# A change to a kernel

A Trainium2 kernel in raw Bass. Each change is traced through the code before it is run; then its result is given, and at the end why.

## The inputs

From the reference program:

~~~python
D_MODEL = 1024
BATCH = 1
SEQ = 512
DEPTH = 1
D_MIX = 2 * D_MODEL
D_POOL = D_MIX // 2
D_MLSTM = D_MIX - D_POOL
POOL_WINDOWS = (2, 4, 8, 16)
N_POOL_GROUPS = len(POOL_WINDOWS)
POOL_GROUP_DIM = D_POOL // N_POOL_GROUPS
N_HEADS = 4
HEAD_DIM = D_MLSTM // N_HEADS
QKV_BLOCK = 4
N_QKV_BLOCKS = D_MLSTM // QKV_BLOCK
CONV_WIDTH = 5
CHUNK = 128
N_DIRS = 2
EPS = 1e-6
NEG_INF = -1e30
DEPTH_2 = 2
N_MIXERS = 2
HEAD_DIM_2 = 64
ROPE_THETA = 10000.0
NORM_EPS = 1e-6
NSA_HEADS = 16
NSA_KV_HEADS = 4
CMP_LEN = 32
CMP_STRIDE = 16
CMP_HIDDEN = 256
SLC_LEN = 64
SLC_TOPK = 16
WIN_LEN = 512
FORCE_BONUS = 1e4
SLC_Q_CHUNK = 16
NSA_IN_DIM = NSA_HEADS * HEAD_DIM_2 + 6 * NSA_KV_HEADS * HEAD_DIM_2 + 3 * NSA_HEADS
SWA_HEADS = 16
SWA_KV_HEADS = 2
SWA_WINDOW = 128
SWA_IN_DIM = SWA_HEADS * HEAD_DIM_2 + 2 * SWA_KV_HEADS * HEAD_DIM_2
Q_BLOCK = 128
D_FF = 2816
CONV_WIDTH_2 = 3
N_A = (DEPTH_2 + 1) // 2
N_B = DEPTH_2 // 2
_drawn_inputs = setup_inputs
def setup_inputs(seed=0):
    out = dict(first_inputs(seed))
    for name, value in second_inputs(seed + 1).items():
        if name != "x":
            out[name + "_2"] = value
    return out
def setup_inputs(seed=0):
    import zlib
    import numpy as np
    out = dict(_drawn_inputs(seed))
    spreads = {}
    factors = {'conv_b': 3.187,
     'nsa_cmp_pe_2': 6.799,
     'nsa_gate_b_2': 3.787,
     'swa_b_qkv_2': 2.982,
     'swa_sinks_2': 59.28,
     'swa_b_o_2': 23.921,
     'ffn_conv_b_2': 3.977,
     'norm_mix_2': 6.056,
     'norm_ffn_2': 2.712,
     'norm_final_2': 7.768}
    for name, (base, spread) in spreads.items():
        noise = np.random.default_rng([zlib.crc32(name.encode()), seed]).standard_normal(out[name].shape)
        drawn = base * np.exp(spread * noise) if base else spread * noise
        out[name] = __import__('jax').numpy.asarray(drawn.astype(out[name].dtype))
    for name, factor in factors.items():
        out[name] = (out[name] * factor).astype(out[name].dtype)
    return out
~~~

## The kernel

This version passes the check below. Parts that the changes do not touch are left out, as marked.

~~~python
from contextlib import ExitStack
import numpy as np
import concourse.bass as bass
from concourse import mybir
F32 = mybir.dt.float32
F32R = mybir.dt.float32r
BF16 = mybir.dt.bfloat16
ALU = mybir.AluOpType
ACT = mybir.ActivationFunctionType
AX = mybir.AxisListType
P = 128
S = 512
NT = S // P
D = 1024
KT = D // P
EPS = 1e-6
HEADS = 4
HD = 256
WINDOWS = (2, 4, 8, 16)
TAPS = 5
UPAD = 2
US = S + 2 * UPAD
HQ = 16
DH = 64
NG = 4
CMP = 31
CP = 32
CLEN = 32
FF = 2816
FT = FF // P
FTAPS = 3
RAW = 4
SPL = 2
STAGES = [("in", 32), ("wo_pool", 8), ("wo_m", 8), ("nsa", 21), ("nsa_o", 8), ("gu0", 2 * FT),
          ("down0", FT), ("swa", 10), ("swa_o", 8), ("gu1", 2 * FT), ("down1", FT)]
W0, T0, _w, _t = {}, {}, 0, 0
for _name, _n in STAGES:
    W0[_name], T0[_name] = _w, _t
    _w += _n
    _t += 0 if _name.startswith("down") else _n
NW = _w
XST = [("in", 8), ("wo_pool", 8), ("wo_m", 8), ("nsa", 8), ("nsa_o", 8), ("gu0", 8), ("down0", FT),
       ("swa", 8), ("swa_o", 8), ("gu1", 8), ("down1", FT)]
X0, _x = {}, 0
for _name, _n in XST:
    X0[_name] = _x
    _x += _n
COLS, _c = {}, 0
for _name, _n in [("g_in", 8), ("g_out", 8), ("pool_scale", 8), ("conv_w", 40), ("conv_b", 8), ("mh", 8),
                  ("skip", 8), ("b_gates", 1), ("g_mix0", 8), ("g_mix1", 8), ("g_ffn0", 8), ("g_ffn1", 8),
                  ("g_fin", 8), ("b_q", 8), ("b_k", 1), ("b_v", 1), ("b_o", 8), ("fcw0", 3 * FT), ("fcw1", 3 * FT),
                  ("fcb0", FT), ("fcb1", FT), ("pe_k", 32), ("pe_v", 32)]:
    COLS[_name] = _c
    _c += _n
NCOL = _c
NROW = 64
POOL_TILES = [(2,), (3,), (4, 5), (6, 7)]
NSA_UNITS = [(c, 1 if i >= 2 else 2, m, i) for i in range(NT) for c in range(0, 8, 1 if i >= 2 else 2) for m in range(2)]
SWA_UNITS = [(c, 2, 0, i) for i in range(NT) for c in range(0, 8, 2)]
def key_tiles(i, swa):
    return range(max(i - 1, 0), i + 1) if swa else range(i + 1)
OUT_DVE = 5
OUT_ORDER = [(0, "dve"), (5, "pool"), (1, "dve"), (2, "dve"), (6, "pool"), (3, "dve"), (4, "dve"), (7, "pool")]
class Steps:
    def __init__(self, eng, sem):
        self.eng, self.sem, self.n, self.off = eng, sem, 0, 0
    def mark(self, ins):
        ins.then_inc(self.sem, 1)
        self.n += 1
        return self.n
    def wait(self, n=None):
        self.eng.wait_ge(self.sem, self.off + (self.n if n is None else n))
def build(nc, a):
    with ExitStack() as ctx:
        def sb(name, shape, dt=F32):
            return ctx.enter_context(nc.sbuf_tensor("sb_" + name, shape, dt))
        def sem(name):
            return ctx.enter_context(nc.semaphore(name))
        R = sb("resid", [P, KT, S])
        XH = sb("x_hi", [P, KT, S], F32R)
        XL = sb("x_lo", [P, KT, S], F32R)
        raw = sb("raw", [P, RAW, KT, P])
        WH = sb("w_hi", [P, SPL, KT, P], F32R)
        WL = sb("w_lo", [P, SPL, KT, P], F32R)
# ... lines 85 to 93 left out
        PS = ctx.enter_context(nc.psum_tensor("ps", [P, 8, S], F32))
        NA = 30712
        arena = sb("arena", [P, NA])
        def col(name, k=0):
            return cols[:, COLS[name] + k:COLS[name] + k + 1]
        def carve(at, *shape):
            n = int(np.prod(shape))
            v = arena[:, at:at + n]
            if len(shape) == 2:
                v = v.rearrange("p (a b) -> p a b", b=shape[1])
            if len(shape) == 3:
                v = v.rearrange("p (a b c) -> p a b c", b=shape[1], c=shape[2])
            if len(shape) == 4:
                v = v.rearrange("p (a b c d) -> p a b c d", b=shape[1], c=shape[2], d=shape[3])
            return v
# ... lines 109 to 111 left out
        U = carve(o_u, KT, US)
        H = carve(o_u, NT, 1024)
        MZ = carve(o_mz, KT, S)
        px = [carve(o_mz + 544 * i, 544) for i in range(3)]
        C = carve(o_c, KT, S)
        Q1, K1 = carve(o_q, KT, S), carve(o_k, KT, S)
        pooled, SZ = Q1, K1
# ... lines 119 to 121 left out
        BD = [carve(o_b + 1024 * i, KT, 32, 4) for i in range(3)]
        wgm = carve(o_b + 3072, 24, 16)
        PW = [carve(o_b, 1280), carve(o_b + 1280, 1280)]
        WD = carve(o_b + 2560, 2, NT, P)
        WE = carve(o_b + 3584, 2, S)
        NM = carve(o_nm, S)
        ACOL = carve(o_nm + S, 8, DH)
# ... lines 129 to 136 left out
        SQ, RMS = carve(0, 2, S), carve(1024, S)
# ... lines 138 to 140 left out
        QN = carve(o + 2048, KT, S)
        KC, VC = carve(o + 6144, 2, S), carve(o + 7168, 2, S)
        KS, KW = carve(o + 8192, 2, S), carve(o + 9216, 2, S)
        VS, VW = carve(o + 10240, NT, NG, 65), carve(o + 11280, NT, NG, 65)
        VN = 96
# ... lines 146 to 149 left out
        OA = carve(o1, NT, 8, 2, DH)
        XB = [carve(o1 + 8192 + 2048 * i, 16, NG, CP) for i in range(2)]
        PE_ = carve(o1 + 8192, 2, 2, S)
        PT_ = carve(o1 + 10240, 2, 2, S)
        o2 = o1 + 12288
        CW2 = carve(o2, 2, 2, P)
        HID = [carve(o2 + 512 + 256 * i, 2, NG, CP) for i in range(2)]
        HIDR = carve(o2 + 1024, NG, 2, 2 * CP)
        BDK = carve(o2 + 1536, 2, P)
        BDV = carve(o2 + 1792, 2, 4, DH)
        RS1 = carve(o2 + 2304, S)
        TS, TM = carve(o2 + 3200, S), carve(o2 + 3712, S)
        GT = carve(o2 + 4224, NT, 48)
        SX = [carve(o1 + 8192 + 512 * i, HQ, CP) for i in range(2)]
        PTC = [carve(o1 + 10240 + 512 * i, 4, P) for i in range(2)]
        assert o2 + 4416 <= NA
        MID = carve(o, FT, S)
        AP_ = carve(o + 11264, 2, S + 2)
        CV = carve(o + 12292, 2, S)
        SA = carve(o + 13316, 2, S)
        TU = carve(o + 14340, 2, S)
        SQ6 = [CV[:, 0], CV[:, 1], SA[:, 0], SA[:, 1]]
        TB = KW
# ... lines 173 to 191 left out
        freed = sem("freed")
# ... lines 193 to 204 left out
        conv_ready, c_ready, mz_raw, mz_ready = sem("conv_ready"), sem("c_ready"), sem("mz_raw"), sem("mz_ready")
        pooled_ready, sz_ready, pool_mm, yp_ready = sem("pooled_ready"), sem("sz_ready"), sem("pool_mm"), sem("yp_ready")
# ... lines 207 to 219 left out
        xb_ready, hid_mm, hid_ready, cmp_mm, cmp_ready = (
            sem(x) for x in ("xb_ready", "hid_mm", "hid_ready", "cmp_mm", "cmp_ready"))
# ... lines 222 to 229 left out
        block = ctx.enter_context(nc.Block())
        def psum(bank, n=S):
            return PS[:, bank, 0:n]
        def xst(name):
            return X0[name]
        @block.sync
        def _(sp):
            for w in range(NW):
                if w >= RAW:
                    sp.wait_ge(tile_split, w - RAW + 1)
                sp.dma_start(raw[:, w % RAW], a["w"][w]).then_inc(raw_in[w % RAW], 16)
                if w == 0:
                    for k in range(KT):
                        sp.dma_start(R[:, k, :], a["x"][:, k, :]).then_inc(x_in[k], 16)
            for k, ready in OUT_ORDER:
                sp.wait_ge(*((out_d, k + 1) if ready == "dve" else (out_p, k - OUT_DVE + 1)))
                sp.dma_start(a["out"][:, k, :], R[:, k, :]).then_inc(out_done, 16)
            sp.wait_ge(out_done, 16 * KT)
        @block.gpsimd
        def _(pool):
            nc.gpsimd.memset(ones[:], 1.0).then_inc(zero_set, 1)
            nc.gpsimd.memset(eps, EPS).then_inc(zero_set, 1)
            for w in range(NW):
# ... lines 253 to 255 left out
                if w == W0["wo_m"] + 1:
                    for j in range(KT):
                        pool.wait_ge(yc_ready, j + 1)
                        pool.wait_ge(mz_ready, j + 1)
                        nc.gpsimd.tensor_tensor(MZ[:, j], C[:, j], MZ[:, j], ALU.mult).then_inc(ym_ready, 1)
            pool.wait_ge(rstd_ready, 7)
            for k in range(OUT_DVE, KT):
# ... lines 263 to 265 left out
        def _(act):
            step = Steps(act, act_step)
            act.dma_start(cols[:], a["cols"]).then_inc(cols_in, 16)
            def constants():
                for dst, name in ((wqkv, "wqkv"), (bdm, "bdm"), (poolw, "pool_w"),
                                  (invc, "invc"), (wg, "wg"), (ident[:], "ident"), (rows[:], "rows"),
                                  (masks32, "masks"), (cmask32, "cmask"),
                                  (place_w[0:16], "place")):
                    act.dma_start(dst, a[name]).then_inc(consts_in, 16)
            def high(w):
                if w >= NW:
                    return
                act.wait_ge(raw_in[w % RAW], 16 * (w // RAW + 1))
                if w >= SPL:
                    act.wait_ge(tile_used, w - SPL + 1)
                nc.scalar.copy(WH[:, w % SPL], raw[:, w % RAW]).then_inc(hi_made, 1)
            def square(q, k, ready=None):
                if ready:
                    act.wait_ge(*ready(k))
                if k == 0 and q:
                    act.wait_ge(rstd_ready, q)
                if k >= 3:
                    act.wait_ge(sq_acc, 7 * q + k - 2)
                nc.scalar.activation(SQ[:, k % 2] if k else RMS, R[:, k], ACT.Square).then_inc(sq_ready, 1)
            def times_gain(ready, gain, used=0):
                if used:
                    act.wait_ge(tile_used, used)
                for k in range(KT):
                    act.wait_ge(*ready(k))
                    nc.scalar.mul(XH[:, k], R[:, k], col(gain, k)).then_inc(xh_ready, 1)
            def root(q, bank=7):
                nc.scalar.activation(warm, eps, ACT.Sqrt)
                act.wait_ge(sq_sum, q + 1)
                nc.scalar.activation(RMS, psum(bank), ACT.Sqrt, scale=1.0 / D, bias=eps).then_inc(std_ready, 1)
            act.wait_ge(cols_in, 16)
            high(0)
            times_gain(lambda k: (x_in[k], 16), "g_in")
            high(1)
            for k in range(KT):
                square(0, k)
            act.wait_ge(zero_set, 2)
            constants()
            high(2)
            root(0)
            for j in range(1, 32):
                high(j + 2)
                if 2 <= j < 2 + KT:
                    act.wait_ge(conv_ready, j - 1)
                    nc.scalar.activation(C[:, j - 2], C[:, j - 2], ACT.Silu).then_inc(c_ready, 1)
                if 17 <= j < 17 + KT:
                    act.wait_ge(freed, j)
                    nc.scalar.activation(SZ[:, j - 17], SZ[:, j - 17], ACT.Silu).then_inc(sz_ready, 1)
                if 25 <= j:
                    act.wait_ge(freed, j)
                    nc.scalar.activation(MZ[:, j - 25], MZ[:, j - 25], ACT.Silu).then_inc(mz_ready, 1)
            act.wait_ge(freed, 32)
            nc.scalar.activation(MZ[:, 7], MZ[:, 7], ACT.Silu).then_inc(mz_ready, 1)
            act.wait_ge(tile_used, W0["wo_pool"])
            for k in range(KT):
                act.wait_ge(yp_ready, k + 1)
                nc.scalar.copy(XH[:, k], SZ[:, k]).then_inc(xh_ready, 1)
            act.wait_ge(xl_ready, X0["wo_pool"] + KT)
            for j in range(KT):
                act.wait_ge(q_mm, 2 * j + 1)
                nc.scalar.copy(Q1[:, j], psum(2)).then_inc(q_out, 1)
                act.wait_ge(q_mm, 2 * j + 2)
# ... lines 332 to 347 left out
            def forward_out(h, i):
                n = NT * h + i
                act.wait_ge(den_ready, n + 1)
                nc.scalar.activation(H[:, i, HD * h:HD * (h + 1)], PS[:, 0, 0:HD], ACT.Copy, scale=dn[:, 2:3]
                                     ).then_inc(fwd_out, 1)
# ... lines 353 to 385 left out
            for k in range(KT):
                act.wait_ge(ym_ready, k + 1)
                nc.scalar.copy(XH[:, k], MZ[:, k]).then_inc(xh_ready, 1)
            act.wait_ge(xl_ready, X0["wo_m"] + KT)
            for dst, name in ((cs, "cos"), (sn, "sin"), (CW1[0], "cmp_w1k"), (CW1[1], "cmp_w1v"), (CW2, "cmp_w2")):
# ... lines 391 to 393 left out
            def two_squares(k):
                act.wait_ge(freed, T0["wo_m"] + k + 1)
                if k >= 2:
                    act.wait_ge(sq_acc, 7 + 2 * (k - 1))
                nc.scalar.activation(SQ[:, 0] if k else RMS, R[:, k], ACT.Square).then_inc(sq_ready, 1)
                nc.scalar.activation(SQ[:, 1] if k else rstd[:], R[:, k], ACT.Square, scale=col("g_out", k)
                                     ).then_inc(sq_ready, 1)
# ... lines 401 to 424 left out
            def c_exp(i):
                act.wait_ge(cs_arg, i + 1)
                nc.scalar.activation(SX[i % 2], SX[i % 2], ACT.Exp).then_inc(cs_exp, 1)
            def c_tout(i):
                act.wait_ge(cs_t, i + 1)
                if i >= 2:
                    act.wait_ge(cs_o, 2 * (i - 1))
                nc.scalar.copy(PTC[i % 2], psum(6).rearrange("p (g t) -> p g t", g=NG)).then_inc(cs_tout, 1)
            def c_out(i):
                for gp in range(2):
                    act.wait_ge(cs_o, 2 * i + gp + 1)
                    nc.scalar.copy(OA[:, i, 4 * gp:4 * gp + 4].rearrange("p c a d -> p (c a d)"), psum(4 + gp)
                                   ).then_inc(cs_out, 1)
            def values_out(n):
                act.wait_ge(tok_t, n + 2)
                g = 2 * (n % 2)
                nc.scalar.copy((VS, VW)[n // 2][:, :, g:g + 2, 0:DH], psum(7).rearrange("p (t g d) -> p t g d", t=NT, d=DH)
                               ).then_inc(tok_out, 1)
# ... lines 443 to 461 left out
            def attention(units, v0, swa):
                def exps(v):
                    c, pairs, m, i = units[v - v0]
                    n = P * len(key_tiles(i, swa))
                    act.wait_ge(nmax, v + 1)
                    if v >= 2:
                        act.wait_ge(pt_mm, v - 1)
                    if swa:
                        act.wait_ge(qb_raw, v - v0 + 1)
                        nc.scalar.activation(esk[:, v % 4], ske[:, v % 4], ACT.Exp)
                    for hh in range(2):
                        for r in range(pairs):
                            ins = nc.scalar.activation(PE_[:, v % 2, hh, n * r:n * (r + 1)],
                                                       PS[:, 2 + 2 * (v % 2) + hh, n * r:n * (r + 1)], ACT.Exp,
                                                       bias=nmr[:, v % 4, hh, r:r + 1])
                    ins.then_inc(p_exp, 1)
                def evac(v):
                    c, pairs, m, i = units[v - v0]
                    n = P * pairs * len(key_tiles(i, swa))
                    act.wait_ge(pt_mm, v + 1)
                    if v >= 2:
                        act.wait_ge(o_mm, v - 1)
                    nc.scalar.copy(PT_[:, v % 2, 1, 0:n], psum(7, n)).then_inc(pt_a, 1)
                last = v0 + len(units)
                exps(v0)
                for v in range(v0, last):
                    if v + 1 < last:
                        exps(v + 1)
                    evac(v)
            def attention_out(stage, n0):
                act.wait_ge(tile_used, W0[stage])
                for c in range(KT):
                    act.wait_ge(oa_mm, n0 + c + 1)
                    nc.scalar.copy(XH[:, c], psum(2 + c % 6)).then_inc(xh_ready, 1)
            def residual_squares(stage, q):
                done = lambda k: (freed, T0[stage] + k + 1)
                for k in range(KT - 1):
                    high(W0[stage] + k + 2)
                    square(q, k, done)
            def ffn(layer, q):
                w0, wd = W0[f"gu{layer}"], W0[f"down{layer}"]
                high(w0 + 1)
                square(q, KT - 1)
                high(w0 + 2)
                root(q)
                for f in range(FT):
                    if f > 0:
                        high(w0 + 2 * f + 2)
                    act.wait_ge(ff_conv, layer * FT + f + 1)
                    nc.scalar.activation(SA[:, f % 2], CV[:, f % 2], ACT.Silu).then_inc(ff_silu, 1)
                    high(w0 + 2 * f + 3)
                def hidden_high(f):
                    act.wait_ge(mid_ready, layer * FT + f + 1)
                    nc.scalar.copy(XH[:, f % 4], MID[:, f]).then_inc(xh_ready, 1)
                act.wait_ge(tile_used, wd)
                for f in range(4):
                    hidden_high(f)
                for f in range(FT):
                    high(wd + f + 2)
                    if f + 4 < FT:
                        act.wait_ge(tile_used, wd + f + 1)
# ... lines 523 to 525 left out
            residual_squares("nsa_o", 3)
            times_gain(lambda k: (freed, T0["nsa_o"] + k + 1), "g_ffn0", W0["gu0"])
            ffn(0, 3)
            act.wait_ge(tile_used, W0["down0"] + FT - 1)
            for dst, name in ((cs, "cos"), (sn, "sin")):
                act.dma_start(dst, a[name]).then_inc(consts_in, 16)
            times_gain(lambda k: (down_added, k + 1), "g_mix1", W0["swa"])
            for k in range(KT):
                square(4, k)
            high(W0["swa"] + 2)
            root(4)
            for j in range(10):
                if j > 0:
                    high(W0["swa"] + j + 2)
                act.wait_ge(freed, T0["swa"] + j + 1)
                b = TB[:, j % 2]
                bias = col("b_k") if j == 0 else col("b_q", j - 1) if j < 9 else col("b_v")
                nc.scalar.activation(b, b, ACT.Identity, bias=bias).then_inc(qb_ready, 1)
            act.wait_ge(tok_t, 6)
            nc.scalar.copy(VS[:, :, 0:2, 0:DH], psum(7).rearrange("p (t g d) -> p t g d", t=NT, d=DH)).then_inc(tok_out, 1)
            attention(SWA_UNITS, len(NSA_UNITS), True)
            attention_out("swa_o", KT)
            residual_squares("swa_o", 5)
            times_gain(lambda k: (freed, T0["swa_o"] + k + 1), "g_ffn1", W0["gu1"])
            ffn(1, 5)
            for k in range(KT):
                act.wait_ge(down_added, KT + k + 1)
                if k == 7:
# ... lines 554 to 563 left out
        def _(dve):
            step = Steps(dve, dve_step)
            def split_rest(x, gain):
                for k in range(KT):
                    dve.wait_ge(xh_ready, X0[x] + k + 1)
                    nc.vector.scalar_tensor_tensor(XL[:, k], R[:, k], col(gain, k), XH[:, k].bitcast(F32),
                                                   ALU.mult, ALU.subtract).then_inc(xl_ready, 1)
            def add_square(q, k):
                dve.wait_ge(sq_ready, 8 * q + k + 1)
                if 7 * q + k > 1:
                    dve.wait_ge(sq_acc, 7 * q + k - 1)
                nc.vector.tensor_tensor(RMS, RMS, SQ[:, k % 2], ALU.add).then_inc(sq_acc, 1)
            def add_two_squares(k):
                for n, total in enumerate((RMS, rstd[:])):
                    dve.wait_ge(sq_ready, 8 + 2 * k + n + 1)
                    dve.wait_ge(sq_acc, 7 + max(2 * (k - 2) + n + 1, 0))
                    nc.vector.tensor_tensor(total, total, SQ[:, n], ALU.add).then_inc(sq_acc, 1)
            def inverse(q, out):
                dve.wait_ge(std_ready, q + 1)
                nc.vector.reciprocal(out, RMS).then_inc(rstd_ready, 1)
                dve.wait_ge(rstd_ready, q + 1)
            def product(stage, j):
                dve.wait_ge(tile_used, W0[stage] + j + 1)
                return (T0[stage] + j) % 2
            def lo(stage, k, src):
                dve.wait_ge(xh_ready, X0[stage] + k + 1)
                nc.vector.tensor_tensor(XL[:, k], src, XH[:, k].bitcast(F32), ALU.subtract).then_inc(xl_ready, 1)
            def add_residual(stage, bias=None, tiles=range(KT), behind=None):
                for k in tiles:
                    b = product(stage, k)
                    if bias:
                        ins = nc.vector.scalar_tensor_tensor(R[:, k], psum(b), col(bias, k), R[:, k], ALU.add, ALU.add)
                    else:
                        ins = nc.vector.tensor_tensor(R[:, k], psum(b), R[:, k], ALU.add)
                    ins.then_inc(freed, 1)
                    if behind and k >= 1:
                        behind(k - 1)
            def norm_tile(k, gain, by):
                nc.vector.scalar_tensor_tensor(R[:, k], R[:, k], col(gain, k), by, ALU.mult, ALU.mult).then_inc(normed, 1)
# ... lines 603 to 625 left out
            for j in range(KT):
# ... lines 627 to 630 left out
                for t in range(1, TAPS):
# ... lines 632 to 636 left out
                    else:
                        ins.then_inc(conv_ready, 1)
                set_up(j)
            for j in range(KT):
# ... lines 641 to 657 left out
            for j in range(KT):
                b = product("in", 16 + j)
                nc.vector.tensor_tensor(SZ[:, j], psum(b), rstd[:], ALU.mult).then_inc(freed, 1)
                if j == 0:
                    step.mark(nc.vector.tensor_tensor(wg, wg, wqkv.rearrange("p n k o -> p (n k o)").unsqueeze(2)
# ... lines 663 to 669 left out
            for j in range(KT):
                b = product("in", 24 + j)
                nc.vector.tensor_tensor(MZ[:, j], psum(b), rstd[:], ALU.mult).then_inc(freed, 1)
            for j in range(KT):
                dve.wait_ge(pool_mm, j + 1)
                dve.wait_ge(sz_ready, j + 1)
                nc.vector.scalar_tensor_tensor(SZ[:, j], psum(2 + j % 2), col("pool_scale", j), SZ[:, j], ALU.mult, ALU.mult
                                               ).then_inc(yp_ready, 1)
# ... lines 678 to 695 left out
            M = t
            step.mark(nc.vector.tensor_tensor_scan(M[0:32], one5[0:32], A[0:32], 0.0, ALU.mult, ALU.max))
            step.mark(nc.vector.tensor_tensor_scan(M[32:64, ::-1], one5[32:64, ::-1], A[32:64, ::-1], 0.0, ALU.mult, ALU.max))
            step.wait()
            nc.vector.tensor_scalar(NM[0:64], M[0:64], -1.0, None, ALU.mult).then_inc(nm_ready, 1)
            nc.vector.tensor_tensor(FM[0:64], F[0:64], M[0:64], ALU.add).then_inc(fm_ready, 1)
            add_residual("wo_pool", tiles=range(2))
# ... lines 703 to 750 left out
            def variance(h0, h1):
                nc.vector.tensor_scalar(rv[:, NT * h0:NT * h1], mv[:, NT * h0:NT * h1, 1], EPS, None, ALU.add
                                        ).then_inc(var_ready, 1)
# ... lines 754 to 768 left out
            def add_skip(j):
                dve.wait_ge(yt_mm, j + 1)
                dve.wait_ge(skip_ready, j + 1)
                nc.vector.scalar_tensor_tensor(C[:, j], psum(2 + j % 6), col("mh", j), C[:, j], ALU.mult, ALU.add
                                               ).then_inc(yc_ready, 1)
# ... lines 774 to 786 left out
            def behind_wo_m(k):
                if k >= 1:
                    add_two_squares(k)
                if k == 1:
                    for kv in range(2):
                        step.mark(nc.vector.memset(XB[kv], 0.0))
                if k == 2:
                    step.mark(nc.vector.memset(BDV, 0.0))
                    step.mark(nc.vector.memset(VS[:, :, :, DH:DH + 1], 1.0))
                    step.mark(nc.vector.memset(VW[:, :, :, DH:DH + 1], 1.0))
                    step.mark(nc.vector.memset(v_pad, 0.0))
                    step.mark(nc.vector.memset(BDK, 0.0))
# ... lines 799 to 808 left out
            ropes = [0]
            def rotary(src, c_, s_, out, scale, signal, first=None):
                if ropes[0]:
                    dve.wait_ge(rope_in, ropes[0])
# ... lines 813 to 839 left out
            for j in range(2):
                nc.vector.tensor_tensor(VC[:, j], psum(product("nsa", j)), rstd[:], ALU.mult).then_inc(freed, 1)
            dve.wait_ge(consts_in, 16 * 15)
            rotary_tables = [(csr, cs), (snr, sn)]
            for dst, src in rotary_tables:
                step.mark(nc.vector.tensor_tensor(dst, src, rstd[:], ALU.mult))
            step.wait()
            dve.wait_ge(xl_ready, X0["nsa"] + KT)
            for j, out in ((2, KC[:, 0]), (3, KC[:, 1])):
                rotary(psum(product("nsa", j)), csr, snr, out, 1.0, freed, t0 + j + 1)
# ... lines 850 to 852 left out
            dve.wait_ge(rope_in, 6)
            dve.wait_ge(freed, t0 + 4)
            compression_input(0, KC)
            for n in range(4):
# ... lines 857 to 862 left out
            def tokens(j):
                b = product("nsa", 16 + j)
                if j >= 2:
                    dve.wait_ge(tok_t, j - 1)
                nc.vector.tensor_tensor((TS, TM)[j % 2], psum(b), rstd[:], ALU.mult).then_inc(freed, 1)
# ... lines 868 to 935 left out
            def attention(units, v0, swa):
                def maxima(v):
# ... lines 938 to 943 left out
                    if not swa:
                        nc.vector.tensor_reduce(low, s_, AX.X, ALU.max, negate=True).then_inc(nmax, 1)
                        return
                    sink = nsk.rearrange("p (a b) -> p a b", a=2)[:, :, c:c + pairs]
# ... lines 948 to 952 left out
                def evac(v):
                    c, pairs, m, i = units[v - v0]
                    n = P * pairs * len(key_tiles(i, swa))
                    dve.wait_ge(pt_mm, v + 1)
                    if v >= 2:
                        dve.wait_ge(o_mm, v - 1)
                    nc.vector.tensor_copy(PT_[:, v % 2, 0, 0:n], psum(6, n)).then_inc(pt_d, 1)
# ... lines 960 to 992 left out
                for v in range(v0, last):
# ... lines 994 to 997 left out
                    output(v)
            def attention_out(stage, n0):
                for c in range(KT):
                    dve.wait_ge(oa_mm, n0 + c + 1)
                    lo(stage, c, psum(2 + c % 6))
            def ffn(layer):
# ... lines 1004 to 1008 left out
                def rest(f):
                    dve.wait_ge(xh_ready, X0[f"down{layer}"] + f + 1)
                    nc.vector.tensor_tensor(XL[:, f % 4], MID[:, f], XH[:, f % 4].bitcast(F32), ALU.subtract).then_inc(xl_ready, 1)
                def hidden(f):
# ... lines 1013 to 1015 left out
                    bank = product(st, 2 * f)
                    nc.vector.tensor_tensor(AP_[:, b, 2:2 + S], psum(bank), rstd[:], ALU.mult).then_inc(freed, 1)
                    dve.wait_ge(freed, t0 + 2 * f + 1)
                    step.mark(nc.vector.tensor_scalar(CV[:, b], AP_[:, b, 0:S], w[0], bias, ALU.mult, ALU.add))
                    step.wait()
# ... lines 1021 to 1024 left out
                    bank = product(st, 2 * f + 1)
                    nc.vector.tensor_tensor(TU[:, b], psum(bank), rstd[:], ALU.mult).then_inc(freed, 1)
                    dve.wait_ge(freed, t0 + 2 * f + 2)
                    dve.wait_ge(ff_silu, layer * FT + f + 1)
                    nc.vector.tensor_tensor(MID[:, f], TU[:, b], SA[:, b], ALU.mult).then_inc(mid_ready, 1)
# ... lines 1030 to 1036 left out
                for k in range(KT):
                    if k < KT - 1:
                        dve.wait_ge(down_mm, (KT - 1) * layer + k + 1)
                    else:
                        dve.wait_ge(tile_used, W0[f"down{layer}"] + FT)
                    nc.vector.tensor_tensor(R[:, k], psum(k), R[:, k], ALU.add).then_inc(down_added, 1)
            attention(NSA_UNITS, 0, False)
# ... lines 1044 to 1083 left out
        def _(pe):
            mm = nc.tensor.matmul
            def norm(q):
                pe.wait_ge(sq_acc, 7 * (q + 1))
                if q == 0:
                    pe.wait_ge(zero_set, 2)
                mm(psum(7), ones[:], RMS, start=True, stop=True).then_inc(sq_sum, 1)
            def two_norms():
                pe.wait_ge(sq_acc, 7 * 3)
                mm(psum(7), ones[:], RMS, start=True, stop=True).then_inc(sq_sum, 1)
                mm(psum(6), ones[:], rstd[:], start=True, stop=True).then_inc(sq_sum, 1)
            def wait_bank(t):
                if t >= 2:
                    pe.wait_ge(freed, t - 1)
            def channel_major(stage, j, n, xname=None):
                w, t = W0[stage] + j, T0[stage] + j
                x = X0[xname or stage]
                wait_bank(t)
                pe.wait_ge(tile_split, w + 1)
                s = w % SPL
                for k in range(KT):
                    if j == 0:
                        pe.wait_ge(xh_ready, x + k + 1)
                        pe.wait_ge(xl_ready, x + k + 1)
                    out = psum(t % 2)
                    mm(out, WH[:, s, k], XH[:, k], start=(k == 0), stop=False)
                    mm(out, WH[:, s, k], XL[:, k], start=False, stop=False)
                    ins = mm(out, WL[:, s, k], XH[:, k], start=False, stop=(k == KT - 1))
                ins.then_inc(tile_used, 1)
            def linear(stage, n=KT, q=None):
                for j in range(n):
                    channel_major(stage, j, n)
                    if j == 0 and q is not None:
                        two_norms() if q == 2 else norm(q)
            def turn_values(n, src, ready, value, bank_free):
                pe.wait_ge(ready, value)
                if bank_free:
                    pe.wait_ge(tok_out, bank_free - 1)
                for i in range(NT):
                    ins = nc.tensor.transpose(PS[:, 7, P * i:P * (i + 1)], src[:, P * i:P * (i + 1)], ident[:])
                ins.then_inc(tok_t, 1)
            def head_scores(h):
                for j in range(NT):
                    if h >= 1:
                        pe.wait_ge(p_ready, 8 * (h - 1) + 2 * j + 2)
                    for e in range(2):
                        ins = mm(psum(2 + j), K1[:, 2 * h + e, P * j:P * (j + 1)], Q1[:, 2 * h + e], start=(e == 0), stop=(e == 1))
                    ins.then_inc(s_mm1, 1)
            linear("in", 32, 0)
            for j in range(KT):
                if j == 0:
                    pe.wait_ge(pooled_ready, KT)
                if j >= 2:
                    pe.wait_ge(yp_ready, j - 1)
                for c in range(2):
                    ins = mm(psum(2 + j % 2), poolw[:, (j // 2) * 4 + 2 * c + j % 2], pooled[:, 2 * (j // 2) + c],
                             start=(c == 0), stop=(c == 1))
                ins.then_inc(pool_mm, 1)
            pe.wait_ge(yp_ready, KT)
            pe.wait_ge(bd_ready, 4)
            for j in range(KT):
                pe.wait_ge(c_ready, j + 1)
                for n in range(2):
                    if j >= 1:
# ... lines 1148 to 1174 left out
            def maxima_rows(h):
                if h == 0:
                    pe.wait_ge(nm_ready, 1)
                    pe.wait_ge(acol_ready, 1)
                else:
                    pe.wait_ge(w_exp, 8 * h)
                    pe.wait_ge(wd_ready, 2 * h)
                for d in range(2):
                    q = slice(32 * d, 32 * d + 32)
                    mm(psum(6 + d), ident[q, 32 * d + h:32 * d + h + 1].broadcast_to([32, P]), NM[q], start=True, stop=True
                       ).then_inc(m_bc, 1)
            def numerators(h):
                pe.wait_ge(p_ready, 8 * (h + 1))
                for i in range(NT):
                    for d in range(2):
                        n = 8 * h + 2 * i + d
                        if n >= 2:
                            pe.wait_ge((fwd_out, bwd_out)[d], NT * h + i)
                        js = range(i + 1) if d == 0 else range(i, NT)
                        for j in js:
                            at = offs[d][j] + (P * (i - j) if d == 0 else P * i)
                            ins = mm(PS[:, n % 2, 0:257], PW[d][:, at:at + P], V1[:, j, h], start=(j == js[0]), stop=(j == js[-1]))
                        ins.then_inc(num_mm, 1)
            maxima_rows(0)
            for h in range(HEADS):
                for j in POOL_TILES[h]:
                    if h >= 1:
                        pe.wait_ge((fwd_out, bwd_out)[(T0["wo_pool"] + j) % 2], NT * h)
                    channel_major("wo_pool", j, KT)
                if h + 1 < HEADS:
                    maxima_rows(h + 1)
                    head_scores(h + 1)
                pe.wait_ge(freed, T0["wo_pool"] + POOL_TILES[h][-1] + 1)
                numerators(h)
            pe.wait_ge(xhat, 12)
# ... lines 1210 to 1220 left out
            pe.wait_ge(consts_in, 16 * 15)
            for kv in range(2):
                for ht in range(2):
                    for m in range(16):
                        ins = mm(PS[:, 2 + kv, P * ht:P * (ht + 1)], CW1[kv][:, m, P * ht:P * (ht + 1)],
                                 XB[kv][:, m].rearrange("p g c -> p (g c)"), start=(m == 0), stop=(m == 15))
                ins.then_inc(hid_mm, 1)
            channel_major("nsa", 16, 21)
            pe.wait_ge(hid_ready, 2)
            for ht in range(2):
                ins = mm(PS[:, 4, 0:P], CW2[:, 0, ht], HID[0][:, ht].rearrange("p g c -> p (g c)"), start=(ht == 0), stop=(ht == 1))
            ins.then_inc(cmp_mm, 1)
            pe.wait_ge(kv_ready, 1)
            for gp in range(2):
                for ht in range(2):
                    ins = mm(PS[:, 5, P * gp:P * (gp + 1)], HIDR[:, 2 * ht + gp].rearrange("p r c -> p (r c)"),
                             CW2[:, 1, ht], start=(ht == 0), stop=(ht == 1))
            ins.then_inc(cmp_mm, 1)
            def c_scores(i):
# ... lines 1240 to 1251 left out
            def c_turn(i):
                pe.wait_ge(cs_norm, i + 1)
                if i >= 1:
                    pe.wait_ge(cs_tout, i)
                for n in range(4):
                    ins = nc.tensor.transpose(PS[:, 6, P * n:P * (n + 1)],
                                              SX[i % 2][:, 4 * n:4 * n + 4].rearrange("p r c -> p (r c)"), ident[:])
                ins.then_inc(cs_t, 1)
            def c_out(i):
                pe.wait_ge(cs_tout, i + 1)
                for n in range(4):
                    if i >= 1 and n % 2 == 0:
                        pe.wait_ge(cs_out, 2 * (i - 1) + n // 2 + 1)
                    ins = mm(PS[:, 4 + n // 2, 256 * (n % 2):256 * (n % 2) + 256], PTC[i % 2][:, n],
                             BDV[:, n // 2].rearrange("p r d -> p (r d)"), start=True, stop=True)
                    if n % 2 == 1:
                        ins.then_inc(cs_o, 1)
# ... lines 1269 to 1292 left out
            pe.wait_ge(cs_out, 8)
            pe.wait_ge(freed, T0["nsa_o"])
            def attention(units, v0, swa):
                def score(v):
                    c, pairs, m, i = units[v - v0]
                    js = key_tiles(i, swa)
                    n, k0 = P * len(js), P * js[0]
                    K = KS[:, 0] if swa else (KS, KW)[m][:, c // 4]
                    if v >= 2:
                        pe.wait_ge(p_exp, v - 1)
                    for r in range(pairs):
                        s_ = [PS[:, 2 + 2 * (v % 2) + hh, n * r:n * (r + 1)] for hh in range(2)]
                        for hh in range(2):
                            half = slice(DH * hh, DH * hh + DH)
                            mm(s_[hh], QN[half, c + r, P * i:P * (i + 1)], K[half, k0:k0 + n], start=True, stop=False)
                        for hh in range(2):
                            if swa and i >= 1:
                                mm(s_[hh][:, 0:P], identb[:], masks[:, 2], start=False, stop=False)
                            ins = mm(s_[hh][:, n - P:n], identb[:], masks[:, 1], start=False, stop=True)
                    ins.then_inc(s_mm, 1)
                def turn(v):
                    c, pairs, m, i = units[v - v0]
                    pe.wait_ge(p_exp, v + 1)
                    if v >= 1:
                        pe.wait_ge(pt_d, v)
                        pe.wait_ge(pt_a, v)
                    for hh in range(2):
                        for n in range(pairs * len(key_tiles(i, swa))):
                            ins = nc.tensor.transpose(PS[:, 6 + hh, P * n:P * (n + 1)], PE_[:, v % 2, hh, P * n:P * (n + 1)],
                                                      ident[:])
                    ins.then_inc(pt_mm, 1)
                def output(v):
                    c, pairs, m, i = units[v - v0]
                    pe.wait_ge(pt_d, v + 1)
                    pe.wait_ge(pt_a, v + 1)
                    if v >= 2:
                        pe.wait_ge(o_done, v - 1)
                    js = key_tiles(i, swa)
                    for hh in range(2):
                        for r in range(pairs):
                            to = VN * (pairs * hh + r)
                            for n, j in enumerate(js):
                                at = 65 * (NG * j + hh + (0 if swa else 2 * (c // 4)))
                                p0 = P * (len(js) * r + n)
                                ins = mm(PS[:, v % 2, to:to + VN], PT_[:, v % 2, hh, p0:p0 + P],
                                         v_rows[0 if swa else m][:, at:at + VN], start=(n == 0), stop=(n == len(js) - 1))
                    ins.then_inc(o_mm, 1)
                last = v0 + len(units)
                score(v0)
                score(v0 + 1)
                turn(v0)
                for v in range(v0, last):
                    if v + 2 < last:
                        score(v + 2)
                    if v + 1 < last:
                        turn(v + 1)
                    output(v)
            def attention_out(stage, n0, units):
                pe.wait_ge(o_done, units)
                for c in range(KT):
                    if c >= 6:
                        pe.wait_ge(xl_ready, X0[stage] + c - 5)
                    for i in range(NT):
                        ins = nc.tensor.transpose(PS[:, 2 + c % 6, P * i:P * (i + 1)], OA[:, i, c].rearrange("p a d -> p (a d)"),
                                                  ident[:])
                    ins.then_inc(oa_mm, 1)
            def ffn(layer, q):
                st, sd = f"gu{layer}", f"down{layer}"
                w0, t0, x0 = W0[st], T0[st], X0[st]
                wd, xd = W0[sd], X0[sd]
                linear(st, 2 * FT, q)
                pe.wait_ge(freed, t0 + 2 * FT - 1)
                last = (t0 + 2 * FT - 1) % 2
                for f in range(FT):
                    s, x = (wd + f) % SPL, f % 4
                    pe.wait_ge(tile_split, wd + f + 1)
                    pe.wait_ge(xh_ready, xd + f + 1)
                    pe.wait_ge(xl_ready, xd + f + 1)
                    for k in (sorted(range(KT), key=lambda k: k == last) if f == 0 else range(KT)):
                        if f == 0 and k == last:
                            pe.wait_ge(freed, t0 + 2 * FT)
                        mm(psum(k), WH[:, s, k], XH[:, x], start=(f == 0), stop=False)
                        mm(psum(k), WH[:, s, k], XL[:, x], start=False, stop=False)
                        ins = mm(psum(k), WL[:, s, k], XH[:, x], start=False, stop=(f == FT - 1))
                        if f == FT - 1 and k < KT - 1:
                            ins.then_inc(down_mm, 1)
                    ins.then_inc(tile_used, 1)
            attention(NSA_UNITS, 0, False)
            attention_out("nsa_o", 0, len(NSA_UNITS))
            linear("nsa_o")
            ffn(0, 3)
# ... lines 1384 to 1398 left out
def _tiles(w):
    k, m = w.shape
    return np.ascontiguousarray(w.reshape(KT, P, m // P, P).transpose(2, 1, 0, 3))
def _vec(v):
    return v.reshape(-1, P).T
_QUADS = [np.arange(16 * q, 16 * q + 16) for q in range(2)]
PERM = np.concatenate([np.concatenate([x, x + 32]) for x in _QUADS])
def _constants():
# ... lines 1407 to 1422 left out
    freq = np.tile(PERM % 32, 2)
    sign = np.tile(np.where(PERM < 32, -1.0, 1.0), 2).astype(np.float32)[:, None]
# ... lines 1425 to 1435 left out
def _layout(i):
# ... lines 1437 to 1448 left out
    nsa = np.concatenate([kv(1), kv(0)[:, k4], kv(2)[:, k4], kv(4)[:, k4], nw[:, :HQ * DH][:, rot(head_nsa)],
                          gates, kv(3), kv(5)], 1)
    sw, sbias = f["swa_w_qkv_2"][0], f["swa_b_qkv_2"][0]
    swa = np.concatenate([sw[:, HQ * DH:HQ * DH + P][:, k2], sw[:, :HQ * DH][:, rot(head_swa)], sw[:, HQ * DH + P:]], 1)
# ... lines 1453 to 1456 left out
    down = [f["ffn_w_down_2"][n].reshape(FT, P, KT, P) for n in range(2)]
# ... lines 1458 to 1463 left out
    def put(name, v):
        c[:, COLS[name]:COLS[name] + v.shape[1]] = v
# ... lines 1466 to 1476 left out
    put("pe_k", np.tile(pe[0].T[PERM], (2, 1)))
    put("pe_v", np.tile(pe[1].T, (2, 1)))
# ... lines 1479 to 1492 left out
def kernel(**inputs):
    import concourse.bacc as bacc
    from concourse.bass_utils import run_bass_kernel_spmd
    nc = bacc.Bacc("TRN2", target_bir_lowering=False, num_devices=1)
    arrays = {**_constants(), **_layout(inputs)}
    arrays = {f"in_{n}": np.ascontiguousarray(v) for n, v in arrays.items()}
    aps = {n[3:]: nc.dram_tensor(n, v.shape, mybir.dt.from_np(v.dtype), kind="ExternalInput").ap() for n, v in arrays.items()}
    aps["out"] = nc.dram_tensor("out", (P, KT, S), F32, kind="ExternalOutput").ap()
    build(nc, aps)
    r = run_bass_kernel_spmd(nc, [arrays], core_ids=[0])
    got = r.results[0]["out"]
    return np.ascontiguousarray(got.transpose(2, 1, 0).reshape(1, S, D))
~~~

## The check

Each version is built for the chip and then run in the instruction-level simulator with its race detector on. The run must end, and the outputs must be finite and agree with the reference within bounds. A version can fail by a data race, a semaphore race, a deadlock, NaN or inf, wrong values, a read of memory that it has not written, or a refusal by the build. The simulator fills memory that was never written with NaN and refuses most reads of bytes that still belong to an earlier tile.

## Change 1, to the kernel above

~~~diff
--- before.py
+++ after.py
@@ -39,6 +39,16 @@
     _w += _n
     _t += 0 if _name.startswith("down") else _n
 NW = _w
+RING = {"in": [0, 1, 2, 3, 4, 5, 6], "gu0": [0, 1, 2, 3, 4, 5], "gu1": [0, 1, 2, 3, 4, 5], "swa": [0, 1, 2, 3, 4, 5]}
+BANK, HELD, _last = [], [], {}
+for _name, _n in STAGES:
+    for _j in range(0 if _name.startswith("down") else _n):
+        _ring = [0, 1, 4, 5] if _name == "nsa" and _j < 16 else RING.get(_name, [0, 1])
+        BANK.append(_ring[_j % len(_ring)])
+        HELD.append(_last.get(BANK[-1], -1))
+        _last[BANK[-1]] = len(BANK) - 1
+def last_in_bank(bank, stage, n):
+    return max((T0[stage] + j for j in range(n) if BANK[T0[stage] + j] == bank), default=-1)
 XST = [("in", 8), ("wo_pool", 8), ("wo_m", 8), ("nsa", 8), ("nsa_o", 8), ("gu0", 8), ("down0", FT),
        ("swa", 8), ("swa_o", 8), ("gu1", 8), ("down1", FT)]
 X0, _x = {}, 0
@@ -309,17 +319,15 @@
             root(0)
             for j in range(1, 32):
                 high(j + 2)
-                if 2 <= j < 2 + KT:
-                    act.wait_ge(conv_ready, j - 1)
-                    nc.scalar.activation(C[:, j - 2], C[:, j - 2], ACT.Silu).then_inc(c_ready, 1)
-                if 17 <= j < 17 + KT:
-                    act.wait_ge(freed, j)
-                    nc.scalar.activation(SZ[:, j - 17], SZ[:, j - 17], ACT.Silu).then_inc(sz_ready, 1)
-                if 25 <= j:
-                    act.wait_ge(freed, j)
-                    nc.scalar.activation(MZ[:, j - 25], MZ[:, j - 25], ACT.Silu).then_inc(mz_ready, 1)
-            act.wait_ge(freed, 32)
-            nc.scalar.activation(MZ[:, 7], MZ[:, 7], ACT.Silu).then_inc(mz_ready, 1)
+                if 8 <= j < 8 + KT:
+                    act.wait_ge(conv_ready, j - 7)
+                    nc.scalar.activation(C[:, j - 8], C[:, j - 8], ACT.Silu).then_inc(c_ready, 1)
+                if 21 <= j < 21 + KT:
+                    act.wait_ge(freed, j - 4)
+                    nc.scalar.activation(SZ[:, j - 21], SZ[:, j - 21], ACT.Silu).then_inc(sz_ready, 1)
+            for j in range(KT):
+                act.wait_ge(freed, 25 + j)
+                nc.scalar.activation(MZ[:, j], MZ[:, j], ACT.Silu).then_inc(mz_ready, 1)
             act.wait_ge(tile_used, W0["wo_pool"])
             for k in range(KT):
                 act.wait_ge(yp_ready, k + 1)
@@ -504,12 +512,16 @@
                 square(q, KT - 1)
                 high(w0 + 2)
                 root(q)
-                for f in range(FT):
-                    if f > 0:
-                        high(w0 + 2 * f + 2)
+                def silu(f):
                     act.wait_ge(ff_conv, layer * FT + f + 1)
                     nc.scalar.activation(SA[:, f % 2], CV[:, f % 2], ACT.Silu).then_inc(ff_silu, 1)
+                high(w0 + 3)
+                for f in range(1, FT):
+                    high(w0 + 2 * f + 2)
+                    silu(0 if f == 1 else f)
                     high(w0 + 2 * f + 3)
+                    if f == 1:
+                        silu(1)
                 def hidden_high(f):
                     act.wait_ge(mid_ready, layer * FT + f + 1)
                     nc.scalar.copy(XH[:, f % 4], MID[:, f]).then_inc(xh_ready, 1)
@@ -534,13 +546,21 @@
                 square(4, k)
             high(W0["swa"] + 2)
             root(4)
-            for j in range(10):
-                if j > 0:
-                    high(W0["swa"] + j + 2)
+            def add_bias(j):
                 act.wait_ge(freed, T0["swa"] + j + 1)
                 b = TB[:, j % 2]
                 bias = col("b_k") if j == 0 else col("b_q", j - 1) if j < 9 else col("b_v")
                 nc.scalar.activation(b, b, ACT.Identity, bias=bias).then_inc(qb_ready, 1)
+            high(W0["swa"] + 3)
+            high(W0["swa"] + 4)
+            add_bias(0)
+            add_bias(1)
+            high(W0["swa"] + 5)
+            add_bias(2)
+            add_bias(3)
+            for j in range(4, 10):
+                high(W0["swa"] + j + 2)
+                add_bias(j)
             act.wait_ge(tok_t, 6)
             nc.scalar.copy(VS[:, :, 0:2, 0:DH], psum(7).rearrange("p (t g d) -> p t g d", t=NT, d=DH)).then_inc(tok_out, 1)
             attention(SWA_UNITS, len(NSA_UNITS), True)
@@ -584,7 +604,7 @@
                 dve.wait_ge(rstd_ready, q + 1)
             def product(stage, j):
                 dve.wait_ge(tile_used, W0[stage] + j + 1)
-                return (T0[stage] + j) % 2
+                return BANK[T0[stage] + j]
             def lo(stage, k, src):
                 dve.wait_ge(xh_ready, X0[stage] + k + 1)
                 nc.vector.tensor_tensor(XL[:, k], src, XH[:, k].bitcast(F32), ALU.subtract).then_inc(xl_ready, 1)
@@ -1093,8 +1113,8 @@
                 mm(psum(7), ones[:], RMS, start=True, stop=True).then_inc(sq_sum, 1)
                 mm(psum(6), ones[:], rstd[:], start=True, stop=True).then_inc(sq_sum, 1)
             def wait_bank(t):
-                if t >= 2:
-                    pe.wait_ge(freed, t - 1)
+                if HELD[t] >= 0:
+                    pe.wait_ge(freed, HELD[t] + 1)
             def channel_major(stage, j, n, xname=None):
                 w, t = W0[stage] + j, T0[stage] + j
                 x = X0[xname or stage]
@@ -1105,7 +1125,7 @@
                     if j == 0:
                         pe.wait_ge(xh_ready, x + k + 1)
                         pe.wait_ge(xl_ready, x + k + 1)
-                    out = psum(t % 2)
+                    out = psum(BANK[t])
                     mm(out, WH[:, s, k], XH[:, k], start=(k == 0), stop=False)
                     mm(out, WH[:, s, k], XL[:, k], start=False, stop=False)
                     ins = mm(out, WL[:, s, k], XH[:, k], start=False, stop=(k == KT - 1))
@@ -1113,7 +1133,7 @@
             def linear(stage, n=KT, q=None):
                 for j in range(n):
                     channel_major(stage, j, n)
-                    if j == 0 and q is not None:
+                    if j == 1 and q is not None:
                         two_norms() if q == 2 else norm(q)
             def turn_values(n, src, ready, value, bank_free):
                 pe.wait_ge(ready, value)
@@ -1135,6 +1155,8 @@
                     pe.wait_ge(pooled_ready, KT)
                 if j >= 2:
                     pe.wait_ge(yp_ready, j - 1)
+                else:
+                    pe.wait_ge(freed, last_in_bank(2 + j, "in", 32) + 1)
                 for c in range(2):
                     ins = mm(psum(2 + j % 2), poolw[:, (j // 2) * 4 + 2 * c + j % 2], pooled[:, 2 * (j // 2) + c],
                              start=(c == 0), stop=(c == 1))
@@ -1227,6 +1249,7 @@
                 ins.then_inc(hid_mm, 1)
             channel_major("nsa", 16, 21)
             pe.wait_ge(hid_ready, 2)
+            pe.wait_ge(freed, T0["nsa"] + 16)
             for ht in range(2):
                 ins = mm(PS[:, 4, 0:P], CW2[:, 0, ht], HID[0][:, ht].rearrange("p g c -> p (g c)"), start=(ht == 0), stop=(ht == 1))
             ins.then_inc(cmp_mm, 1)
@@ -1361,16 +1384,15 @@
                 w0, t0, x0 = W0[st], T0[st], X0[st]
                 wd, xd = W0[sd], X0[sd]
                 linear(st, 2 * FT, q)
-                pe.wait_ge(freed, t0 + 2 * FT - 1)
-                last = (t0 + 2 * FT - 1) % 2
+                order = sorted(range(KT), key=lambda k: last_in_bank(k, st, 2 * FT))
                 for f in range(FT):
                     s, x = (wd + f) % SPL, f % 4
                     pe.wait_ge(tile_split, wd + f + 1)
                     pe.wait_ge(xh_ready, xd + f + 1)
                     pe.wait_ge(xl_ready, xd + f + 1)
-                    for k in (sorted(range(KT), key=lambda k: k == last) if f == 0 else range(KT)):
-                        if f == 0 and k == last:
-                            pe.wait_ge(freed, t0 + 2 * FT)
+                    for k in (order if f == 0 else range(KT)):
+                        if f == 0 and last_in_bank(k, st, 2 * FT) >= 0:
+                            pe.wait_ge(freed, last_in_bank(k, st, 2 * FT) + 1)
                         mm(psum(k), WH[:, s, k], XH[:, x], start=(f == 0), stop=False)
                         mm(psum(k), WH[:, s, k], XL[:, x], start=False, stop=False)
                         ins = mm(psum(k), WL[:, s, k], XH[:, x], start=False, stop=(f == FT - 1))
~~~

### Trace

1. Hunks in order.
 - Tables: `RING`, `BANK`, `HELD`, `last_in_bank` map each projection tile to a PSUM bank and its previous holder.
 - ACT "in" loop: Silu of C moves to j=8..15, SZ to j=21..28, MZ after the loop. Semaphores: conv_ready, freed.
 - ACT ffn: silu(0) and silu(1) move behind later `high` calls.
 - ACT swa: bias order against `high`.
 - DVE `product` returns `BANK`.
 - PE `wait_bank` and `channel_major` use `HELD` and `BANK`; the norm moves to j==1.
 - PE pool products: new freed wait for banks 2 and 3.
 - PE nsa: new wait `freed >= T0["nsa"] + 16` before bank 4.
 - PE ffn: down's first pass is reordered with per-bank waits.

2. Tables by hand. T0: in 0, wo_pool 32, wo_m 40, nsa 48, nsa_o 69, gu0 77, swa 121, swa_o 131, gu1 139. "in" tile j is in bank j%7. wo_pool and wo_m keep j%2, equal to the old parity since 32 and 40 are even. nsa 0..15 cycle 0,1,4,5; nsa 16..20 take 0,1,0,1,0. nsa_o j=0 is now bank 0 where (69)%2 gave 1, but PE and DVE both take it from `BANK`. The printed parity `(T0["wo_pool"] + j) % 2` still equals the real bank. The `down` stages append nothing, matching `_t += 0`. Indices agree.

3. Does `HELD` protect each reuse? "in" tile 7, bank 0: HELD=0, so freed >= 1. Tile 31, bank 3: HELD=24, so freed >= 25. The printed DVE frees go in tile order, so the count names the tile. wo_pool tile 2 is held by tile 0, as before. wo_m tile 0 is held by 38, freed >= 39, the old t-1. nsa j=16, bank 0, is held by j=12: freed >= 61, weaker than before but the true holder. j=17 waits for j=13, freed >= 62.

4. `HELD` ignores non-projection users of the banks. Before "in", PE has written none of banks 2..6, and norm(0) uses bank 7. Before nsa, banks 4 and 5 held `psum(2 + j % 6)` read by `add_skip`; yc_ready leads to ym_ready, then to wo_m's xh_ready, which PE waits for in full at wo_m j=0. So those reads are over.

 Before gu0, banks 2..7 held `attention_out` transposes, read by ACT into XH and by DVE into XL. nsa_o's j=0 waits for all xh_ready and xl_ready. The same holds for swa_o and gu1.

 Before swa, all banks hold down0 sums, and HELD names only a gu0 tile. swa tile 0 writes bank 0 after xh_ready x+1, which `times_gain` gives only after down_added 1, the read of bank 0. Tile 1 comes after all eight. The xh_ready wait closes it.

5. Uses after each stage. Pool products: j=0 waits `last_in_bank(2,"in",32)+1` = 31, j=1 waits 32 (tiles 30 and 31). From there all 32 tiles are freed, so banks 4..6 are clear too. Is there a cycle? DVE frees all MZ tiles before its first `pool_mm` wait, so no.

 nsa: `PS[:, 4]` and `PS[:, 5]` follow freed >= 64, meaning j=15 is freed. Could DVE hold tile 15 back for cmp_mm? The printed order has rotary work and compression input before `tokens`; the lines between are partly left out, and the printed ones show no such wait.

 swa's last tiles use banks 2 and 3, and attention scores start there. The PE lines before that attention are left out. The V tile's bias (add_bias(9)) waits freed T0+10, and ACT's own copy waits tok_t 6 for the V turn; whether PE waits qb_ready 10 in the turn is not printed. No fault can be based on it.

6. Norm after j==1. Could root block the weights of tile 1? "in": `high(0)`, `high(1)`, squares, `high(2)` (tile_used >= 1), `root(0)`. PE: tile 0, tile 1, norm. Tile 1 needs only high(1) and its split. ffn: `high(w0 + 1)`, last square, `high(w0 + 2)` (needs tile 0), root. The high of w0 came from `residual_squares` at k=6. swa: highs for swa and swa+1 come from down's `high(wd + f + 2)` at f=20 and 21, then `high(swa+2)`, root(4). All run. For nsa the ACT lines around root are left out. RMS is overwritten by root only after sq_sum, so the later matmul read is safe.

7. ACT "in" loop. j=1: high(3) waits tile_used >= 2, fine. j=8: high(10) waits tile_used 9; tile 8 (bank 1) needs freed >= 2, which DVE gives after rstd with no printed need of c_ready. Then conv_ready 1 is awaited. j=15: high(17) needs tile 15, hence freed >= 9; conv_ready 8 precedes that. j=21: high(23) needs tile 21, freed >= 15; then freed >= 17 for SZ[0], which is tile 16: right. j=28: freed >= 24, SZ[7]. j=31: high(33) needs tile 31, freed >= 25. MZ[j] waits 25+j. Each Silu still follows its writer; c_ready, sz_ready and mz_ready reach eight each. Their printed consumers (PE after yp_ready, DVE after MZ, Pool after wo_m+1) come later. set_up's body is left out.

8. ACT ffn. Highs: w0+3, then 2f+2 and 2f+3 for f=1..21, the same list. f=1: high(w0+4) needs tile 2 and high(w0+5) tile 3, both in fresh banks, so no free is needed. silu(0), silu(1) in order: DVE finishes f=0 after ff_silu 1, then makes ff_conv 2 from tile 2. Middle f=10: high(w0+22) needs tile 20, whose holder is tile 14; silu(10). Last f=21: high(w0+45) needs tile 43, held by tile 37. SA[f%2] is rewritten after ff_conv f+1, issued by DVE after MID f-2 was formed. No cycle.

9. swa. Highs 3,4, bias 0,1, high 5, bias 2,3, then 6..11 with bias 4..9: same list. high(+5) needs tile 3, bank 3, no free within swa. high(+8) needs tile 6, freed >= 122, long given. Each bias j needs tile j, whose high was issued earlier. TB's two slots are governed by DVE lines left out; ACT's per-tile waits are unchanged.

10. down's first pass. last_in_bank: 0→42, 1→43, 2..5→38..41, 6 and 7→-1. Order 6,7,2,3,4,5,0,1. Bank 7 held the norm sum: root's read gives std_ready, then rstd, then freed values that PE has already waited for. Bank 6 was read in `attention_out`. Banks 0..5 wait for their own tile. `tile_used` still rides on the last matmul. At f=21 the order is 0..7, so `down_mm` counts match.

11. Does another read rest on the dropped stricter freed waits? c_scores' inputs may rest on freed >= T0+16; the explicit new wait restores it before cmp_mm. PE attention keeps `freed >= T0["nsa_o"]`. DVE's XL and ACT's XH writes rest on tile_used and xh_ready, unchanged.

12. Weighing. No fault follows from printed lines. The riskiest new access is compression's write to bank 4 after nsa tiles used it, closed by `pe.wait_ge(freed, T0["nsa"] + 16)`; next is swa tile 0 into a down bank, closed by xh_ready through down_added. Remaining doubt sits in unseen ACT order at nsa and PE waits before swa attention. The forecast is a pass.

Verdict before the run: it passes the check (chance of passing: 82 in 100).

### Result

The version passed the check. It also gave the right result on a Trainium2 chip.

## Why change 1 passed

A near version failed with a data race:

~~~text
PsumBankConflict: PSUM bank conflict (core 0): PE WRITE(ps) and the earlier DVE READ(ps) both use PSUM bank 4, partitions 0-31, and nothing orders them: the earlier instruction is DVE instruction #525 and engine PE is only synchronized with DVE instructions through #515.
[cut]
~~~

From that version to this one:

~~~diff
--- before.py
+++ after.py
@@ -1250,4 +1250,5 @@
             channel_major("nsa", 16, 21)
             pe.wait_ge(hid_ready, 2)
+            pe.wait_ge(freed, T0["nsa"] + 16)
             for ht in range(2):
                 ins = mm(PS[:, 4, 0:P], CW2[:, 0, ht], HID[0][:, ht].rearrange("p g c -> p (g c)"), start=(ht == 0), stop=(ht == 1))
~~~

`BANK` now puts nsa tiles 0 to 15 in banks 0, 1, 4 and 5. The compression products also write banks 4 and 5: `PS[:, 4, 0:P]` and then `PS[:, 5, P * gp:P * (gp + 1)]`. Those writes do not go through `wait_bank`, so `HELD` does not guard them.

Just before them `channel_major("nsa", 16, 21)` takes bank 0, whose holder is nsa tile 12: `HELD` is 60, so PE waits only for freed 61. Bank 4 was last filled by tile 14 and bank 5 by tile 15, which need freed 63 and 64. `pe.wait_ge(freed, T0["nsa"] + 16)` is freed 64 and covers both.

The near version lacks only that line. Its message reports a PE write against an earlier DVE read in bank 4, partitions 0-31, with PE synchronized through DVE #515 and the read at #525. It does not name the lines; the likely pair is the `CW2` product and the DVE read of tile 14. `pe.wait_ge(hid_ready, 2)` evidently did not order them.

The rule comes from the message, and the Trainium skill's PSUM page agrees: TensorE and VectorE must not meet in one bank and quadrant. In the kernel before the change, projections used only banks 0 and 1, so this could not arise. This version also ran right on a chip; no chip run of the near version is shown.

The trace in hindsight. The forecast was right. Step 5 decided it: it found the compression writes to banks 4 and 5 and closed them with freed >= 64; step 12 named the bank 4 write as riskiest.

Step 11 is imprecise where it says that the new wait "restores it before cmp_mm". In the printed lines the old wait before that product was t - 1 = 63, that is T0 + 15, so 64 is one stricter at that point; the old `wait_bank` asked for 64 only at nsa tile 17, whose place in the PE order is not printed. The step's conclusion stands.

Step 3's tile-order claim for "in", step 5 on the swa turn and step 6 on the nsa root rested partly on left-out lines. The pass settles those open doubts for the simulator's check.

To carry over. When projection tiles are spread over more PSUM banks, check every direct write to those banks that bypasses the ring's own wait: it must be ordered after the free of the last tile in its bank, by a wait for that free or for something later that implies it, since a wait for another bank's holder may be too early.
